# Rework of the first projection's loads and order, the planner's dependency and port model, the memory-key GEMM and the DMA scratch size

A Trainium2 kernel in Tile, reviewed for correctness before it was run.

## The reference

~~~python
import jax, jax.numpy as jnp
from jax import lax
import numpy as np
D_MODEL = 1024
BATCH = 1
SEQ = 512
DEPTH = 2
GRID_W = 64
HEAD_DIM = 64
NA_HEADS = (D_MODEL // 2) // HEAD_DIM
GQA_Q_HEADS = (D_MODEL // 2) // HEAD_DIM
GQA_KV_HEADS = GQA_Q_HEADS // 4
NA_KH_MAX = 8
NA_KW = 16
ROPE_THETA = 10000.0
Q_BLOCK = 128
NA_WIDTH = NA_HEADS * HEAD_DIM
GQA_WIDTH = GQA_Q_HEADS * HEAD_DIM
KV_WIDTH = GQA_KV_HEADS * HEAD_DIM
MIX_WIDTH = NA_WIDTH + GQA_WIDTH
IN_SPLITS = [NA_WIDTH, NA_WIDTH, NA_WIDTH, GQA_WIDTH, KV_WIDTH, KV_WIDTH]
IN_WIDTH = sum(IN_SPLITS)
IN_SPLIT_POINTS = [int(p) for p in np.cumsum(IN_SPLITS)[:-1]]
MEM_LEN = 256
MEM_HEADS = 4
MEM_HEAD_DIM = 128
MEM_WIDTH = MEM_HEADS * MEM_HEAD_DIM
D_FF = ((8 * D_MODEL // 3 + 127) // 128) * 128
CONV_W = 3
EPS = 1e-6
NEG_INF = -1e30
kernel_name = "hybrid_na_gqa_memxattn_convffn_encoder"
def rms_norm(x, g):
    x32 = x.astype(jnp.float32)
    y = x32 * lax.rsqrt(jnp.mean(x32 * x32, axis=-1, keepdims=True) + EPS)
    return (y * g.astype(jnp.float32)).astype(x.dtype)
def rope_tables(s):
    t = jnp.arange(s)
    pos = jnp.stack([t // GRID_W, t % GRID_W], axis=-1).astype(jnp.float32)
    n_f = HEAD_DIM // 4
    inv_freq = ROPE_THETA ** (-jnp.arange(n_f, dtype=jnp.float32) / n_f)
    ang = pos[:, :, None] * inv_freq
    return jnp.cos(ang), jnp.sin(ang)
def apply_axial_rope(x, cos, sin):
    b, s, h, dh = x.shape
    xr = x.astype(jnp.float32).reshape(b, s, h, 2, 2, dh // 4)
    x1, x2 = xr[..., 0, :], xr[..., 1, :]
    c = cos[None, :, None]
    sn = sin[None, :, None]
    out = jnp.stack([x1 * c - x2 * sn, x1 * sn + x2 * c], axis=-2)
    return out.reshape(b, s, h, dh).astype(x.dtype)
def neighbourhood_attention(q, k, v, rpb, rows):
    b, s, h, dh = q.shape
    kh = min(NA_KH_MAX, rows)
    q = q.reshape(b, rows, GRID_W, h, dh)
    k = k.reshape(b, rows, GRID_W, h, dh)
    v = v.reshape(b, rows, GRID_W, h, dh)
    r = jnp.arange(rows)
    row_start = jnp.clip(r - kh // 2, 0, rows - kh)
    row_idx = row_start[:, None] + jnp.arange(kh)[None, :]
    k_rows = k[:, row_idx]
    v_rows = v[:, row_idx]
    scores = jnp.einsum('brqhd,brikhd->bhrqik', q, k_rows,
                        preferred_element_type=jnp.float32) * (dh ** -0.5)
    c = jnp.arange(GRID_W)
    col_start = jnp.clip(c - NA_KW // 2, 0, GRID_W - NA_KW)
    col_valid = (c[None, :] >= col_start[:, None]) & (c[None, :] < col_start[:, None] + NA_KW)
    row_off = row_idx - r[:, None] + (NA_KH_MAX - 1)
    col_off = jnp.clip(c[None, :] - c[:, None], -(NA_KW - 1), NA_KW - 1) + (NA_KW - 1)
    bias = rpb[:, row_off[:, None, :, None], col_off[None, :, None, :]]
    scores = scores + bias[None].astype(jnp.float32)
    scores = jnp.where(col_valid[None, None, None, :, None, :], scores, NEG_INF)
    p = jax.nn.softmax(scores, axis=(-2, -1))
    o = jnp.einsum('bhrqik,brikhd->brqhd', p.astype(v.dtype), v_rows)
    return o.reshape(b, s, h * dh)
def gqa_block_attention(q, k, v):
    b, s, hq, dh = q.shape
    hkv = k.shape[2]
    g = hq // hkv
    nblk = s // Q_BLOCK
    qb = q.reshape(b, nblk, Q_BLOCK, hkv, g, dh).transpose(1, 0, 2, 3, 4, 5)
    scale = dh ** -0.5
    def one_block(qi):
        sc = jnp.einsum('bqkgd,bskd->bkgqs', qi, k, preferred_element_type=jnp.float32) * scale
        p = jax.nn.softmax(sc, axis=-1)
        return jnp.einsum('bkgqs,bskd->bqkgd', p.astype(v.dtype), v)
    o = lax.map(one_block, qb)
    return o.transpose(1, 0, 2, 3, 4, 5).reshape(b, s, hq * dh)
def hybrid_mixer(h, w_in, rpb, q_norm, k_norm, w_out, rows, cos, sin):
    b, s, _ = h.shape
    proj = h @ w_in
    na_q, na_k, na_v, g_q, g_k, g_v = jnp.split(proj, IN_SPLIT_POINTS, axis=-1)
    na_shape = (b, s, NA_HEADS, HEAD_DIM)
    na_out = neighbourhood_attention(na_q.reshape(na_shape), na_k.reshape(na_shape),
                                     na_v.reshape(na_shape), rpb, rows)
    g_q = apply_axial_rope(rms_norm(g_q.reshape(b, s, GQA_Q_HEADS, HEAD_DIM), q_norm), cos, sin)
    g_k = apply_axial_rope(rms_norm(g_k.reshape(b, s, GQA_KV_HEADS, HEAD_DIM), k_norm), cos, sin)
    g_v = g_v.reshape(b, s, GQA_KV_HEADS, HEAD_DIM)
    gqa_out = gqa_block_attention(g_q, g_k, g_v)
    return jnp.concatenate([na_out, gqa_out], axis=-1) @ w_out
def memory_cross_attention(h, mem_n, w_q, w_kv, w_o):
    b, s, _ = h.shape
    m = mem_n.shape[1]
    q = (h @ w_q).reshape(b, s, MEM_HEADS, MEM_HEAD_DIM)
    kv = (mem_n @ w_kv).reshape(b, m, 2, MEM_HEADS, MEM_HEAD_DIM)
    k, v = kv[:, :, 0], kv[:, :, 1]
    sc = jnp.einsum('bqhd,bmhd->bhqm', q, k, preferred_element_type=jnp.float32) * (MEM_HEAD_DIM ** -0.5)
    p = jax.nn.softmax(sc, axis=-1)
    o = jnp.einsum('bhqm,bmhd->bqhd', p.astype(v.dtype), v).reshape(b, s, MEM_WIDTH)
    return o @ w_o
def conv_ffn(h, w_up, conv_w, conv_b, w_down):
    u = h @ w_up
    up = jnp.pad(u, ((0, 0), (1, 1), (0, 0)))
    u = up[:, :-2] * conv_w[0] + up[:, 1:-1] * conv_w[1] + up[:, 2:] * conv_w[2] + conv_b
    gate, val = jnp.split(u, 2, axis=-1)
    return (jax.nn.silu(gate) * val) @ w_down
def setup_inputs(seed: int = 0) -> dict:
    key = jax.random.key(seed)
    ks = jax.random.split(key, 24)
    f32 = jnp.float32
    def normal(k, shape, scale):
        return jax.random.normal(k, shape, f32) * scale
    def gain(k, shape):
        return 1.0 + 0.02 * jax.random.normal(k, shape, f32)
    L = DEPTH
    return {
        "x": normal(ks[0], (BATCH, SEQ, D_MODEL), 1.0),
        "mem": normal(ks[1], (BATCH, MEM_LEN, D_MODEL), 1.0),
        "norm_mix": gain(ks[2], (L, D_MODEL)),
        "w_in": normal(ks[3], (L, D_MODEL, IN_WIDTH), D_MODEL ** -0.5),
        "na_rpb": normal(ks[4], (L, NA_HEADS, 2 * NA_KH_MAX - 1, 2 * NA_KW - 1), 0.1),
        "gqa_q_norm": gain(ks[5], (L, HEAD_DIM)),
        "gqa_k_norm": gain(ks[6], (L, HEAD_DIM)),
        "w_out": normal(ks[7], (L, MIX_WIDTH, D_MODEL), MIX_WIDTH ** -0.5),
        "norm_mem_q": gain(ks[8], (L, D_MODEL)),
        "norm_mem_kv": gain(ks[9], (L, D_MODEL)),
        "w_mem_q": normal(ks[10], (L, D_MODEL, MEM_WIDTH), D_MODEL ** -0.5),
        "w_mem_kv": normal(ks[11], (L, D_MODEL, 2 * MEM_WIDTH), D_MODEL ** -0.5),
        "w_mem_o": normal(ks[12], (L, MEM_WIDTH, D_MODEL), MEM_WIDTH ** -0.5),
        "norm_ffn": gain(ks[13], (L, D_MODEL)),
        "w_up": normal(ks[14], (L, D_MODEL, 2 * D_FF), D_MODEL ** -0.5),
        "conv_w": normal(ks[15], (L, CONV_W, 2 * D_FF), CONV_W ** -0.5),
        "conv_b": normal(ks[16], (L, 2 * D_FF), 0.02),
        "w_down": normal(ks[17], (L, D_FF, D_MODEL), D_FF ** -0.5),
        "norm_final": gain(ks[18], (D_MODEL,)),
    }
def reference(x, mem, norm_mix, w_in, na_rpb, gqa_q_norm, gqa_k_norm, w_out,
              norm_mem_q, norm_mem_kv, w_mem_q, w_mem_kv, w_mem_o,
              norm_ffn, w_up, conv_w, conv_b, w_down, norm_final):
    s = x.shape[1]
    rows = s // GRID_W
    cos, sin = rope_tables(s)
    for l in range(DEPTH):
        x = x + hybrid_mixer(rms_norm(x, norm_mix[l]), w_in[l], na_rpb[l],
                             gqa_q_norm[l], gqa_k_norm[l], w_out[l], rows, cos, sin)
        x = x + memory_cross_attention(rms_norm(x, norm_mem_q[l]), rms_norm(mem, norm_mem_kv[l]),
                                       w_mem_q[l], w_mem_kv[l], w_mem_o[l])
        x = x + conv_ffn(rms_norm(x, norm_ffn[l]), w_up[l], conv_w[l], conv_b[l], w_down[l])
    return rms_norm(x, norm_final)
_drawn_inputs = setup_inputs
def setup_inputs(seed=0):
    import zlib
    import numpy as np
    out = dict(_drawn_inputs(seed))
    spreads = {}
    factors = {'norm_mix': 8.0,
     'na_rpb': 3.788,
     'gqa_q_norm': 8.0,
     'gqa_k_norm': 8.0,
     'norm_mem_q': 8.0,
     'norm_mem_kv': 8.0,
     'conv_b': 2.692,
     'norm_final': 2.91}
    for name, (base, spread) in spreads.items():
        noise = np.random.default_rng([zlib.crc32(name.encode()), seed]).standard_normal(out[name].shape)
        drawn = base * np.exp(spread * noise) if base else spread * noise
        out[name] = __import__('jax').numpy.asarray(drawn.astype(out[name].dtype))
    for name, factor in factors.items():
        out[name] = (out[name] * factor).astype(out[name].dtype)
    return out
~~~

## The kernel before

This version passed the check below.

Parts that the change does not touch are left out, as marked.

~~~python
import re
from contextlib import ExitStack
import numpy as np
import concourse.bass as bass
import concourse.tile as tile
from concourse import mybir
from concourse.masks import make_identity
from concourse._compat import with_exitstack
F32 = mybir.dt.float32
F32R = mybir.dt.float32r
AF = mybir.ActivationFunctionType
ALU = mybir.AluOpType
AX = mybir.AxisListType
PSUM = bass.MemoryType.PSUM
DRAM = bass.MemoryType.DRAM
P = 128
S = 512
D = 1024
DEPTH = 2
GW = 64
ROWS = 8
NB = S // P
KC = D // P
HD = 64
MEMN = 256
MB = MEMN // P
D_FF = 2816
NF = D_FF // P
GROUPS = [(0, 8), (8, 7), (15, 7)]
EPS = 1e-6
BIG = 3.0e38
MASKED = -1.0e30
WIN = [0, 64, 192, 256]
WTYPE = [0, 1, 1, 2]
NA_ORDER = [("q", 0), ("k", 0), ("q", 1), ("k", 1), ("v", 0), ("q", 2), ("k", 2), ("q", 3), ("k", 3)]
G_MIX, G_MQ, G_MKV, G_FFN, CW, CB = 0, 8, 16, 24, 32, 32 + 6 * NF
NPAR = CB + 2 * NF
NA_FILL = 2050
GQA_FILL = [1850] * 16 + [3450, 2900, 2400, 2400]
MEM_FILL = [1, 1, 2, 2, 1, 3, 1, 3, 1, 3, 1]
N_ROWS = 3
LATE = 3600
N_RAW, N_W, AHEAD, AHEAD_HELD, N_WARM, N_LATE, N_FIRST = 2, 4, 2, 5, 6, 4, (12, 22)
ENGINES = range(5)
E_PE, E_ACT, E_DVE, E_POOL, E_SP = ENGINES
HANDOVER, BYTES_PER_NS, LANDING, IN_FLIGHT = 40.0, 230.0, 1450.0, 8
IN_PSUM = ("mm", "sc", "tr")
ASIDE = {"mm": 1, "r": 9, "t": 9, "s": 9}
PLANS = [((60.0, 300.0, 300.0, 300.0, 0.0), 300, margin, ASIDE, 3) for margin in (40.0, 80.0, 120.0)]
def columns(ap):
    n = 1
    for _, c in ap.ap[1:]:
        n *= c
    return n
def tag_of(tensor):
    return re.sub(r"(_\d+)+$", "", tensor.name)
class Step:
    __slots__ = ("i", "engine", "name", "call", "reads", "writes", "busy", "length", "moved", "shared", "needs", "frees",
                 "opens", "tiles")
    def __init__(self, i, engine, name, call, args, kwargs):
        self.i, self.engine, self.name, self.call = i, engine, name, (call, args, kwargs)
        self.reads, self.writes = [], []
        for n, a in [*enumerate(args), *kwargs.items()]:
            if hasattr(a, "tensor") or type(a).__name__ == "Tile":
                a = a if hasattr(a, "ap") and not callable(a.ap) else a[:]
                (self.writes if n in (0, "out", "accum_out") else self.reads).append(a)
        self.needs, self.frees, self.opens, self.tiles, self.moved = set(), set(), [], [], 0
        if name == "dma_start":
            self.busy = self.length = 450.0
            self.moved = 4
            for c in self.writes[0].shape:
                self.moved *= c
        elif name == "make_identity":
            self.busy = self.length = 1200.0
        else:
            self.busy, self.length = self.times()
        wide = [a for a in self.reads if columns(a) > 16]
        self.shared = engine == E_POOL or (
            engine == E_DVE and len(wide) > 1 and all(tag_of(a.tensor) not in IN_PSUM for a in wide))
    def times(self):
        n = max(columns(a) for a in (self.writes if self.engine == E_PE else self.reads + self.writes))
        if self.engine == E_PE:
            busy = max(110.0, (n + 32) / 2.4)
            if self.reads[0].dtype == F32 and self.name != "transpose":
                busy = 312.0 if n > 64 else 222.0
            return busy, busy + 170.0
        narrow = min(a.ap[0][1] for a in self.writes) < P
        if self.engine == E_ACT:
            busy = 68.0 + 0.805 * n if any(tag_of(a.tensor) in IN_PSUM for a in self.reads) else 85.0 + 0.855 * n
            busy += 105.0 * (n > 1) * sum(columns(a) == 1 for a in self.reads) + 93.0 * (len(self.writes) > 1)
            return busy + 110.0 * narrow, busy + 105.0 + 100.0 * (len(self.writes) > 1)
        wide = sum(columns(a) > 16 for a in self.reads)
        if self.engine == E_DVE:
            if self.name == "tensor_tensor_reduce":
                return 382.0, 540.0
# ... lines 96 to 106 left out
class Taped:
# ... lines 108 to 111 left out
    def matmul(self, out, lhsT, rhs, **k):
        n = 1
        for d in rhs.shape[1:]:
            n *= d
        self.ns += max(107.0, (n + 32) / 2.4)
        self.tape.take(self.engine, "matmul", self.calls.matmul, (out, lhsT, rhs), k)
class Tape:
    def __init__(self):
        self.steps, self.tag, self.users, self.opened = [], {}, {}, {}
        self.written, self.read = {}, {}
    def take(self, engine, name, call, args, kwargs):
        s = Step(len(self.steps), engine, name, call, args, kwargs)
        for a, w in [(a, False) for a in s.reads] + [(a, True) for a in s.writes]:
            if type(a.tensor).__name__ == "Tile":
                self.touch(s, a, w)
        s.needs.discard(s.i)
        for x in s.needs:
            self.steps[x].frees.add(s.i)
        self.steps.append(s)
    def touch(self, s, a, writes):
        t = a.tensor
        row = 1
        for d in t.shape[1:]:
            row *= d
        if t.name not in self.written:
            tag = self.tag[t.name] = tag_of(t)
            self.written[t.name] = np.full((-(-t.shape[0] // 32), row), -1, np.int32)
            self.read[t.name], self.users[t.name] = {}, []
            s.opens.append(t.name)
            self.opened.setdefault(tag, []).append(t.name)
        if t.name not in s.tiles:
            s.tiles.append(t.name)
            self.users[t.name].append(s.i)
            s.needs.add(self.users[t.name][0])
        last, readers = self.written[t.name], self.read[t.name]
        part = np.zeros(last.shape, bool)
        if self.tag[t.name] in IN_PSUM:
            part[:] = writes = True
        else:
            at = np.array([a.offset % row])
            for step, c in a.ap[1:]:
                at = (at[:, None] + (np.arange(c) * step)[None, :]).ravel()
            p = a.offset // row
            part[p // 32 : (p + a.ap[0][1] - 1) // 32 + 1, at] = True
        s.needs.update(int(x) for x in np.unique(last[part]) if x >= 0)
        if not writes:
            assert (last[part] >= 0).all(), f"{s.name} reads what is not written yet: {t.name}"
            readers[s.i] = readers[s.i] | part if s.i in readers else part
            return
        for x in list(readers):
            if x != s.i and (readers[x] & part).any():
                s.needs.add(x)
                readers[x] = readers[x] & ~part
                if not readers[x].any():
                    del readers[x]
        last[part] = s.i
    def due(self, start, rank):
        later = [[] for _ in self.steps]
        for tag, tiles in self.opened.items():
            tiles = sorted(tiles, key=lambda t: rank[self.users[t][0]])
            for a, b in zip(tiles, tiles[self.bufs.get(tag, len(tiles)) :]):
                first = self.users[b][0]
                for x in self.users[a]:
                    if rank[x] < rank[first]:
                        later[x].append(first)
        at, now = [0.0] * len(self.steps), 0.0
        by_rank = sorted(self.steps, key=lambda s: rank[s.i])
        for s in by_rank:
            if s.engine == E_PE:
                now = start[s.i]
            at[s.i] = now + 30000.0 * (s.engine != E_PE)
        for s in reversed(by_rank):
            long = HANDOVER + (s.busy + LANDING + s.moved / BYTES_PER_NS if s.moved else s.length)
            for x in s.frees:
                same = self.steps[x].engine == s.engine and not s.moved
                at[s.i] = min(at[s.i], at[x] - (s.busy if same else long))
            for x in later[s.i]:
                at[s.i] = min(at[s.i], at[x] - long)
        return at
    def run(self, due, rank, patience, ahead, margin=0.0, aside={}, order=None, rng=None):
        steps = self.steps
        todo = [len(s.needs) for s in steps]
        start, ready, free = [-1.0] * len(steps), [0.0] * len(steps), [0.0] * 5
        taken, open_to = [], [[] for _ in ENGINES]
        program = [[] for _ in ENGINES]
        for i in order or sorted(range(len(steps)), key=lambda i: rank[i]):
            program[steps[i].engine].append(i)
        head = [0] * 5
        slow = [1.0] * len(steps) if rng is None else [1.0 + 0.04 * rng.random() * (s.engine != E_PE) for s in steps]
        late = [margin] * len(steps) if rng is None else [80.0 * rng.random() for _ in steps]
        for s in steps:
            if not todo[s.i]:
                open_to[s.engine].append(s.i)
        slots = {tag: [0.0] * self.bufs.get(tag, len(o)) for tag, o in self.opened.items()}
        left = {t: len(u) for t, u in self.users.items()}
        waiting = {tag: sorted(o, key=lambda t: rank[self.users[t][0]]) for tag, o in self.opened.items()}
        ends = {}
        port = memory = 0.0
        flying = [0.0] * IN_FLIGHT
        def room(s):
            t = 0.0
            for x in s.opens:
                tag = self.tag[x]
                n = len(slots[tag])
                if not n or not order and x != waiting[tag][0] and (n <= aside.get(tag, n) or x not in waiting[tag][:5]):
                    return None
                t = max(t, min(slots[tag]))
            return t
        for _ in steps:
# ... lines 221 to 262 left out
            taken.append(i)
            open_to[s.engine].remove(i)
            for x in s.opens:
                tag = self.tag[x]
                slots[tag].remove(min(slots[tag]))
                waiting[tag].remove(x)
            for x in s.tiles:
                left[x] -= 1
                ends[x] = max(ends.get(x, 0.0), end)
                if not left[x]:
                    slots[self.tag[x]].append(ends[x] + HANDOVER)
            for x in s.frees:
                q = steps[x]
                same = q.engine == s.engine and not s.moved
                ready[x] = max(ready[x], t + (0.0 if s.engine == E_PE else busy) if same else end + HANDOVER)
                todo[x] -= 1
                if not todo[x]:
                    open_to[q.engine].append(x)
        return max(start), start, taken
    def plan(self, log=None):
        n = len(self.steps)
        best = None
        for patience, ahead, margin, aside, rounds in PLANS:
            rank, at, now = list(range(n)), [0.0] * n, 0.0
            for s in self.steps:
                at[s.i] = now
                now += s.busy * (s.engine == E_PE)
            for _ in range(rounds):
                r = self.run(self.due(at, rank), rank, patience, ahead, margin, aside)
                if r is None:
                    if log:
                        log("stuck")
                    break
                at = r[1]
                under = [self.run(None, rank, (0.0,) * 5, 0, order=r[2], rng=np.random.default_rng(k)) for k in range(3)]
                mean = sum(u[0] if u else 1e9 for u in under) / len(under)
                if log:
# ... lines 300 to 303 left out
    def play(self, tc):
# ... lines 305 to 308 left out
        for i in self.plan():
            call, args, kwargs = self.steps[i].call
            call(*args, **kwargs)
            while n < len(issued):
                if type(issued[n]).__name__ != "BassTilePoolBoundary":
                    if issued[n].engine in last:
                        tc.add_manual_dep(issued[n], last[issued[n].engine], follows, reason="planned")
# ... lines 316 to 339 left out
class Filler:
# ... lines 341 to 359 left out
    def finish(self):
# ... lines 361 to 365 left out
        self.late.flush()
def weave(n, steps, filler, quanta):
    last = max(st[0] for st in steps if st)
    for s in range(n + last):
# ... lines 370 to 376 left out
def encoder_kernel(ctx: ExitStack, tc: tile.TileContext, t: dict, out: bass.AP):
    nc = tc.nc
    tape = Tape()
    PE, ACT, DVE, POOL, SP = (
        Taped(tape, e, calls) for e, calls in zip(ENGINES, (nc.tensor, nc.scalar, nc.vector, nc.gpsimd, nc.sync)))
    late = Late(PE)
    cpool = ctx.enter_context(tc.tile_pool(name="cpool", bufs=1))
    xpool = ctx.enter_context(tc.tile_pool(name="xpool", bufs=1))
    wpool = ctx.enter_context(tc.tile_pool(name="wpool", bufs=N_W))
    rpool = ctx.enter_context(tc.tile_pool(name="rpool", bufs=21))
    tpool = ctx.enter_context(tc.tile_pool(name="tpool", bufs=14))
    spool = ctx.enter_context(tc.tile_pool(name="spool", bufs=24))
    psum = ctx.enter_context(tc.tile_pool(name="psum", bufs=2, space=PSUM))
    uid = [0]
    def nm(s):
        uid[0] += 1
        return f"{s}_{uid[0]}"
    def rtile(shape, dt=F32R):
        return rpool.tile([P, *shape], dt, tag="r", name=nm("r"), padded_shape=[P, *pad(shape)])
# ... lines 396 to 403 left out
    def tmp(shape=(S,)):
        return tpool.tile([P, *shape], F32, tag="t", name=nm("t"))
    def small(n):
        return spool.tile([P, n], F32, tag="s", name=nm("s"), padded_shape=[P, 16])
    def ps(tag, bufs):
        return psum.tile([P, S], F32, tag=tag, name=nm(tag), bufs=bufs)
# ... lines 410 to 415 left out
    def raw_tile():
# ... lines 417 to 419 left out
        else:
            raw = wpool.tile([P, nk, ncol], F32, tag="raw", name=nm("raw"), bufs=N_RAW)
# ... lines 422 to 427 left out
    def emit_split(act=ACT, cuts=2):
# ... lines 429 to 436 left out
        else:
            hi = wpool.tile([P, nk, ncol], F32R, tag="hi", name=nm("hi"))
            lo = wpool.tile([P, nk, ncol], F32R, tag="lo", name=nm("lo"))
# ... lines 440 to 443 left out
        ready.append((hi, lo))
    def get_w(key, ahead=AHEAD):
        n = done[0]
        assert plan[n][0] == key, (plan[n][0], key)
# ... lines 448 to 459 left out
        return w
    def cols(key, w, k0, nk, c0, ncol, eng="P"):
        src = w[k0 * P : (k0 + nk) * P, c0 : c0 + ncol].rearrange("(k p) c -> p k c", p=P)
        plan.append((key, [(lambda r: r, src)], nk, ncol, eng))
    def plan_up(l, j):
        cols(("up", j, 0), t["w_up"][l], 0, KC, P * j, P)
        cols(("up", j, 1), t["w_up"][l], 0, KC, D_FF + P * j, P)
    def plan_down(l, g):
        for m in range(KC):
            held = l + 1 == DEPTH and g + 1 == len(GROUPS) and m >= 2
            cols(("down", g, m), t["w_down"][l], *GROUPS[g], P * m, P, "Pr" if held else "P")
    def plan_wide(name, w, c0, eng="PPPP"):
        for kq in range(4):
            cols((name, kq), w, 2 * kq, 2, c0, 512, eng[kq])
    def plan_layer(l):
        w_in, w_out = t["w_in"][l], t["w_out"][l]
        for n, p in NA_ORDER:
            if n == "v":
                plan_wide("v", w_in, 1024, "DPDP")
            else:
                eng = {("q", 0): "D", ("k", 0): "D", ("q", 1): "Dx"}.get((n, p), "P") if l == 0 else "P"
                cols((n, p), w_in, 0, KC, (0 if n == "q" else 512) + P * p, P, eng)
        for kh in range(2):
            cols(("gkv", kh), w_in, 4 * kh, 4, 2048, 256)
        plan_wide("gq", w_in, 1536)
        for mp in range(4):
            cols(("outn", mp), w_out, 0, 4, 256 * mp, 256, "P")
        for m in range(4):
            cols(("memk", m), t["w_mem_kv"][l], 0, KC, P * m, P)
        plan_wide("memv", t["w_mem_kv"][l], 512)
        for mp in range(4):
            c = slice(256 * mp, 256 * mp + 256)
            plan.append((("outg", 0, mp), [
                (lambda r: r[0:64], w_out[512:768, c].rearrange("(k p) c -> p k c", p=64)),
                (lambda r: r[64:128], w_out[768:1024, c].rearrange("(k p) c -> p k c", p=64)),
# ... lines 495 to 507 left out
    def get_wide(name):
        return [get_w((name, kq), min(AHEAD, 3 - kq)) for kq in range(4)]
    def mm3(ps, ah, al, bh, bl, start, stop):
        PE.matmul(ps, ah, bh, start=start, stop=False)
        PE.matmul(ps, ah, bl, start=False, stop=False)
        PE.matmul(ps, al, bh, start=False, stop=stop)
    def gemm_T(ps, w, ops, ks, first, last, c=slice(0, P)):
        wh, wl = w
        for k in ks:
            mm3(ps, wh[:, k, c], wl[:, k, c], *ops[k], k == first, k == last)
    xT = [xpool.tile([P, S], F32, tag=f"x{c}", name=f"xT{c}") for c in range(KC)]
    par = cpool.tile([P, DEPTH, NPAR], F32, name="par")
    ones = cpool.tile([P, 1], F32, name="ones")
    DVE.memset(ones, 1.0)
    FIRST = [0, (0, 0, 2), 1, (1, 0, 2), 2, (0, 2, 4), 3, (1, 2, 4), (2, 0, 4), 4, (0, 4, 8), 5, (1, 4, 8), (2, 4, 8), 6, 7]
    ACT.dma_start(par[:, 0, 0:8], t["par"][:, 0, 0:8])
    first_loads = []
    for n in FIRST:
        if isinstance(n, int):
            SP.dma_start(xT[n], t["xT"][n * P : (n + 1) * P, :])
            continue
        u, k0, k1 = n
        if u == len(first_loads):
            first_loads.append(raw_tile())
        raw, loads = first_loads[u]
        (ACT if u < 2 and k0 == 0 else SP).dma_start(raw[:, k0:k1], loads[0][1][:, k0:k1])
    ACT.copy(small(1), ones)
    qkg = cpool.tile([P, DEPTH, 2, HD], F32, name="qkg")
    gfin = cpool.tile([P, KC], F32, name="gfin")
    geps = cpool.tile([P, 2, NB], F32, name="geps")
    def load_parameters():
        SP.dma_start(par[:, 0, 8:], t["par"][:, 0, 8:])
        SP.dma_start(par[:, 1], t["par"][:, 1])
        SP.dma_start(qkg, t["qkg"])
        SP.dma_start(gfin, t["gfin"])
    ident = cpool.tile([P, P], F32, name="ident")
    tape.take(E_POOL, "make_identity", lambda out: make_identity(nc, out), (ident[:],), {})
    mhalf = cpool.tile([P, 16], F32, name="mhalf")
    DVE.memset(mhalf, -0.5)
    def rsqrt(src, n, scale, factor=1.0):
        v = small(n)
        DVE.tensor_scalar(v, src, scale * factor, EPS * factor, op0=ALU.mult, op1=ALU.add)
        r = small(n)
        POOL.tensor_tensor(r, v, mhalf[:, :n], op=ALU.pow)
        return r, v
    def row_rep(rstd, n, tag, bufs, copy):
        pr = ps_t()
        for b in range(n):
            PE.matmul(pr[:, b * P : (b + 1) * P], rstd[:, b : b + 1].to_broadcast([P, P]), ident,
                      start=True, stop=True)
        rep = tpool.tile([P, n * P], F32, tag=tag, name=nm(tag), bufs=bufs)
        copy(rep, pr[:, : n * P])
        return rep, pr[:, : n * P]
    class Norm:
        def __init__(self, gcol=None, l=None, cols=slice(0, S)):
            self.gcol, self.l, self.acc, self.last, self.cols, self.n = gcol, l, None, None, cols, cols.stop - cols.start
            if gcol is not None:
                self.hi, self.lo = [xpool.tile([P, KC, S], F32R, tag="xg", name=nm("xg"), bufs=2) for _ in range(2)]
                self.ops = [(self.hi[:, c, :], self.lo[:, c, :]) for c in range(KC)]
        def close(self, c, pm):
            DVE.tensor_add(pm, pm, xT[c])
            DVE.tensor_copy(xT[c], pm)
            self.operand(c, src=pm)
            self.square(c)
        def operand(self, c, act=ACT, src=None, dve=DVE, hi_only=False, lo_only=False):
            src = xT[c] if src is None else src
            g = par[:, self.l, self.gcol + c : self.gcol + c + 1]
            hi, lo = self.ops[c]
            if not lo_only:
                act.activation(hi, src, AF.Copy, scale=g)
            if not hi_only:
                dve.scalar_tensor_tensor(lo, src, g, f(hi), op0=ALU.mult, op1=ALU.subtract)
        def square(self, c, act=ACT, eng=None):
            sq = tmp((self.n,))
            act.activation(sq, xT[c][:, self.cols], AF.Square)
            eng = eng or (POOL if self.gcol is not None and c < KC - 1 else DVE)
            if self.acc is None:
                self.acc = sq
            elif c == KC - 1 and self.gcol is None:
                self.last = sq
            elif c == 1:
                acc = tmp((self.n,))
                eng.tensor_add(acc, self.acc, sq)
                self.acc = acc
            else:
                eng.tensor_add(self.acc, self.acc, sq)
        def stat(self, factor=1.0):
            nb = self.n // P
# ... lines 596 to 607 left out
        def spread(self, copy=ACT.copy):
            self.rep, self.psum = row_rep(self.rstd, self.n // P, "rep", 1, copy)
    def split_psum(hi, lo, ps, scale=None):
        if scale is None:
            ACT.copy(hi, ps)
            DVE.tensor_sub(lo, ps, f(hi))
        else:
            ACT.mul(hi, ps, scale)
            DVE.scalar_tensor_tensor(lo, ps, scale, f(hi), op0=ALU.mult, op1=ALU.subtract)
    def normalise(e, sums, col, eng=DVE):
        eng.tensor_scalar(e, e, sums[:, col : col + 1], 1.0, op0=ALU.mult, op1=ALU.mult)
    def split_out(o32):
        hi, lo = rpair()
        ACT.copy(hi, o32)
        POOL.tensor_sub(lo, o32, f(hi))
        return hi, lo
    def load_mem():
        raw = [rtile((4, MEMN), F32) for _ in range(2)]
        for i in range(2):
            SP.dma_start(raw[i], t["memT"][i * 512 : (i + 1) * 512, :].rearrange("(k p) n -> p k n", p=P))
        return raw
    mops = []
    def memory_prepare(l):
        mops.clear()
        raw = load_mem()
        yield
        for c in range(KC):
            if c % 2 == 0:
                mg = rtile((2, 2, MEMN))
            g = par[:, l, G_MKV + c : G_MKV + c + 1]
            hi, lo = mg[:, 0, c % 2, :], mg[:, 1, c % 2, :]
            src = raw[c // 4][:, c % 4, :]
            ACT.activation(hi, src, AF.Copy, scale=g)
            DVE.scalar_tensor_tensor(lo, src, g, f(hi), op0=ALU.mult, op1=ALU.subtract)
            mops.append((hi, lo))
            if c % 2 == 1:
                yield
    mem_rstd = cpool.tile([P, MB], F32, name="mem_rstd")
    mem_rep = cpool.tile([P, MEMN], F32, name="mem_rep")
    def mem_stat():
        acc = None
        for i in range(KC // 2):
            sq = tmp((2, MEMN))
            SP.dma_start(sq, t["memT"][i * 256 : (i + 1) * 256, :].rearrange("(k p) n -> p k n", p=P))
            yield
            ACT.activation(sq, sq, AF.Square)
# ... lines 654 to 660 left out
        for b in range(MB):
            PE.matmul(pv[:, b : b + 1], acc[:, 0, b * P : (b + 1) * P], ones, start=True, stop=True)
        v = small(MB)
        DVE.tensor_scalar(v, pv[:, 0:MB], 1.0 / D, EPS, op0=ALU.mult, op1=ALU.add)
        POOL.tensor_tensor(mem_rstd, v, mhalf[:, :MB], op=ALU.pow)
        yield
        pr = ps_t()
        for b in range(MB):
            PE.matmul(pr[:, b * P : (b + 1) * P], mem_rstd[:, b : b + 1].to_broadcast([P, P]), ident,
                      start=True, stop=True)
        ACT.copy(mem_rep, pr[:, :MEMN])
        yield
    warm = ps_t()
    for _ in range(N_WARM):
        PE.matmul(warm[:, 0:P], ident, ident, start=True, stop=True)
    nn = Norm(G_MIX, 0)
    for n in FIRST:
        if isinstance(n, int):
            nn.operand(n, ACT, dve=DVE, hi_only=n == 0)
            continue
        u, k0, k1 = n
        if u == len(ready):
            if plan[u][4][1:] == "r":
                ready.append((rtile((KC, P)), rtile((KC, P))))
            else:
                ready.append(tuple(wpool.tile([P, KC, P], F32R, tag=tag, name=nm(tag)) for tag in ("hi", "lo")))
        raw, (hi, lo) = raws[u], ready[u]
        k = slice(k0, k1)
        if (u, k0) == (0, 0):
            DVE.tensor_copy(hi[:, k], raw[:, k])
        else:
            ACT.copy(hi[:, k], raw[:, k])
        DVE.tensor_sub(lo[:, k], raw[:, k], f(hi)[:, k])
        if (u, k0) == (0, 0):
            nn.operand(0, lo_only=True, dve=DVE)
        if k1 == KC:
            raws[u] = None
    for c in range(KC):
        nn.square(c, ACT, DVE)
    for l in range(DEPTH):
        xg = nn.ops
        mix = nn
        bias = [None] * 4
        def load_bias(p):
            bias[p] = [rtile((4, 256), F32) for _ in range(2)]
            for j in range(2):
                SP.dma_start(bias[p][j][:, 0:3, :], t["bias"][l, 2 * p + j])
        def project_first():
            w, pms = {}, {}
            for u, k0, k1 in ((0, 0, 2), (1, 0, 2), (0, 2, 4), (1, 2, 4), (2, 0, 4), (0, 4, 6),
                              (1, 4, 6), (2, 4, 6), (0, 6, 8), (1, 6, 8), (2, 6, 8)):
                if u not in w:
                    w[u], pms[u] = get_w(NA_ORDER[u]), ps_s() if u < 2 else ps_mm()
                if (u, k0) == (0, 0):
                    continue
                if (u, k0) == (1, 0):
                    for v, a, b, k in ((0, 0, 0, 0), (0, 1, 0, 0), (0, 0, 0, 1), (0, 0, 1, 0), (1, 0, 0, 0), (1, 0, 0, 1),
                                       (0, 1, 0, 1), (0, 0, 1, 1), (1, 0, 1, 0), (1, 0, 1, 1), (1, 1, 0, 0), (1, 1, 0, 1)):
                        PE.matmul(pms[v], w[v][a][:, k], xg[k][b], start=(a, b, k) == (0, 0, 0), stop=False)
                    continue
                gemm_T(pms[u], w[u], xg, range(k0, k1), 0, KC - 1)
            load_bias(0)
            load_parameters()
            mix.stat()
            def evict():
                mix.spread(DVE.tensor_copy)
                for u in range(3):
                    split_qk(*NA_ORDER[u], pms[u])
            late(0.7, evict)
            yield
        qk, held = {}, []
        def project_qk(n, p):
            w = get_w((n, p))
            pm = ps_mm() if p else ps_s()
            for k in range(0, KC, 2):
                gemm_T(pm, w, xg, range(k, k + 2), 0, KC - 1)
                if k + 2 < KC:
                    yield
# ... lines 739 to 963 left out
        def gqa_turn_q(b, tq):
            tr = ps_t()
            for i in range(4):
                PE.transpose(tr[:, i * P : (i + 1) * P], tq[:, i * P : (i + 1) * P], ident)
            gq[b] = rtile((2, 4, P))
            split_q(tr.rearrange("p (i n) -> p i n", i=4), gq[b])
        ga, gpt = {}, {}
        def gqa_scores(u):
            i, b = divmod(u, NB)
            sc = [ps_s() for _ in range(2)]
            for j in range(2):
                for part in range(2):
                    PE.matmul(sc[j], gq[b][:, j, i], gk[j][:, part], start=part == 0, stop=part == 1)
            nmx, sums = small(2), small(2)
            es = []
            for j in range(2):
                c, h = slice(j, j + 1), slice(2 * i + j, 2 * i + j + 1)
                DVE.tensor_reduce(nmx[:, c], sc[j], axis=AX.X, op=ALU.max, negate=True)
                DVE.tensor_mul(nmx[:, c], nmx[:, c], gr[b][:, h])
                e = tmp()
                ACT.activation(e, sc[j], AF.Exp, bias=nmx[:, c], scale=gr[b][:, h], accum_out=sums[:, c])
                es.append(e)
            ga[u] = es, sums
        def gqa_normalise(u):
            es, sums = ga[u]
# ... lines 989 to 992 left out
        def gqa_transpose_p(u):
            es = ga.pop(u)
            i, b = divmod(u, NB)
            if b == 0:
                ws = [xpool.tile([P, KC, S], F32R, tag="xg", name=nm("xg"), bufs=2) for _ in range(2)]
# ... lines 998 to 1028 left out
        def out_na():
            yield lambda: parts[3] is not None
            for m in range(KC):
# ... lines 1032 to 1039 left out
                yield
        def close_rows(n, ops, ready, norm):
            w, rows = [], []
            yield lambda: ready(1)
# ... lines 1044 to 1054 left out
            def begin(m):
                if m // 2 == len(w):
                    w.append(get_w(("outg", 0, m // 2)))
                rows.append((ps_mm(), w[m // 2], slice(P * (m % 2), P * (m % 2) + P)))
                gemm_T(*rows[m][:2], ops, range(3), 0, 3, rows[m][2])
            begin(n)
            for m in range(KC):
                if m == len(rows):
                    begin(m)
                pm, ws, c = rows[m]
                gemm_T(pm, ws, ops, [3], 0, 3, c)
                norm.close(m, pm)
        memk, memv = [], []
        def memory_keys():
            yield lambda: len(mops) == KC
            for h in range(4):
                if h % 2 == 0:
                    kt = rtile((2, 2, MEMN))
                    memk.extend((kt[:, i, 0, :], kt[:, i, 1, :]) for i in range(2))
                pm = ps_mm()[:, :MEMN]
                w = get_w(("memk", h))
                gemm_T(pm, w, mops, range(0, 4), 0, KC - 1)
                yield
                gemm_T(pm, w, mops, range(4, 8), 0, KC - 1)
                u = tmp((MEMN,))
                DVE.tensor_mul(u, pm, mem_rep)
                ACT.copy(memk[h][0], u)
                DVE.tensor_sub(memk[h][1], u, f(memk[h][0]))
                yield
        def memory_values():
            w = get_wide("memv")
            memv.extend(rpair() for _ in range(MB))
            for b in range(MB):
                pm = ps_mm()
                bs = slice(b * P, b * P + P)
                for k in range(KC):
                    wh, wl = (v[:, k % 2, :] for v in w[k // 2])
                    mm3(pm, mops[k][0][:, bs], mops[k][1][:, bs], wh, wl, k == 0, k == KC - 1)
                    if k % 2 == 1 and k + 1 < KC:
                        yield
                split_psum(*memv[b], pm, mem_rstd[:, b : b + 1])
                yield
        if l > 0:
            load_bias(0)
        units = [project_v() if n == "v" else project_qk(n, p) for n, p in NA_ORDER]
        nns = []
        attn_fill = Filler(
# ... lines 1102 to 1286 left out
        def down_last(g):
# ... lines 1288 to 1290 left out
            def scale(half, m):
                xc = xT[m][:, 256 * half : 256 * half + 256]
                DVE.tensor_scalar(xc, xc, gfin[:, m : m + 1], 1.0, op0=ALU.mult, op1=ALU.mult)
            def finish(norm, last=False):
                norm.spread()
                y = [rtile((4, 256), F32) for _ in range(2)]
# ... lines 1297 to 1361 left out
def _bias_index():
    q = np.arange(P)
    k = np.arange(256)
    ro = (k % ROWS)[None, :] - (q % ROWS)[:, None] + ROWS - 1
    ci = np.empty((P, 3, 256), np.int64)
    for y, (q0, k0) in enumerate(((0, 0), (16, 8), (48, 32))):
        qc, kc = q0 + q // ROWS, k0 + k // ROWS
        s0 = np.clip(qc - 8, 0, GW - 16)[:, None]
        dc = kc[None, :] - qc[:, None]
        ci[:, y] = np.where((kc >= s0) & (kc < s0 + 16), dc + 15, 31)
    return np.broadcast_to(ro[:, None, :], ci.shape), ci
def kernel(**inputs):
    import concourse.bacc as bacc
    from concourse.bass_utils import run_bass_kernel_spmd
    a = {k: np.ascontiguousarray(v) for k, v in inputs.items()}
    L = DEPTH
    def chunks(v):
        return v.reshape(L, -1, P).transpose(2, 0, 1)
    order = _head_order()
    arrays = {
        "xT": a["x"].reshape(ROWS, GW, D).transpose(2, 1, 0).reshape(D, S),
        "memT": a["mem"].reshape(MEMN, D).T,
        "par": np.concatenate(
            [chunks(a[n]) for n in ("norm_mix", "norm_mem_q", "norm_mem_kv", "norm_ffn")]
            + [chunks(a["conv_w"][:, i]) for i in range(3)] + [chunks(a["conv_b"])], axis=2),
        "gfin": a["norm_final"].reshape(KC, P).T,
        "rope": _rope_tables(),
        "qkg": np.broadcast_to(np.stack([a[n][:, order] for n in ("gqa_q_norm", "gqa_k_norm")], axis=1), (P, L, 2, HD)),
    }
    rpb = np.pad(a["na_rpb"], ((0, 0), (0, 0), (0, 0), (0, 1)), constant_values=MASKED)
    ro, ci = _bias_index()
    arrays["bias"] = rpb[:, :, ro, ci]
    arrays["w_in"] = a["w_in"][:, :, _in_order()]
    for n in ("w_out", "w_mem_q", "w_mem_kv", "w_mem_o", "w_up", "w_down"):
        arrays[n] = a[n]
    arrays = {f"in_{n}": np.ascontiguousarray(v) for n, v in arrays.items()}
    nc = bacc.Bacc("TRN2", target_bir_lowering=False, num_devices=1)
    t = {n[3:]: nc.dram_tensor(n, v.shape, mybir.dt.from_np(v.dtype), kind="ExternalInput").ap() for n, v in arrays.items()}
    out = nc.dram_tensor("out_0", (D, S), F32, kind="ExternalOutput").ap()
    with tile.TileContext(nc, schedule_with_timeline_sim=True) as tc:
        encoder_kernel(tc, t, out)
    r = run_bass_kernel_spmd(nc, [arrays], core_ids=[0])
    y = r.results[0]["out_0"]
    return np.ascontiguousarray(y.reshape(D, GW, ROWS).transpose(2, 1, 0)).reshape(1, S, D)
~~~

## The change

The change aims to start the first three projections sooner. The layer-0 mix gain rides as a 513th column of each `xT` chunk, weights arrive in two-chunk pieces interleaved with `xT`, and all three raw weight tiles are kept out of the two-slot `raw` tag. The planner stops treating a tile's first user as something later users must wait to finish: they only follow its start, and its model of the Vector/GpSimd shared port is refined. Memory keys use one 512-column matmul over the hi and lo halves, plus a 256-column correction. The DMA scratch is cut to make SBUF room.

~~~diff
--- before.py
+++ after.py
@@ -44,8 +44,10 @@
 ENGINES = range(5)
 E_PE, E_ACT, E_DVE, E_POOL, E_SP = ENGINES
 HANDOVER, BYTES_PER_NS, LANDING, IN_FLIGHT = 40.0, 230.0, 1450.0, 8
 IN_PSUM = ("mm", "sc", "tr")
+TWO_INPUTS = ("tensor_add", "tensor_sub", "tensor_mul", "tensor_tensor", "scalar_tensor_tensor")
+FAST = ("tensor_scalar", "tensor_copy")
 ASIDE = {"mm": 1, "r": 9, "t": 9, "s": 9}
 PLANS = [((60.0, 300.0, 300.0, 300.0, 0.0), 300, margin, ASIDE, 3) for margin in (40.0, 80.0, 120.0)]
 def columns(ap):
     n = 1
@@ -55,17 +57,18 @@
 def tag_of(tensor):
     return re.sub(r"(_\d+)+$", "", tensor.name)
 class Step:
     __slots__ = ("i", "engine", "name", "call", "reads", "writes", "busy", "length", "moved", "shared", "needs", "frees",
-                 "opens", "tiles")
+                 "after", "leads", "opens", "tiles")
     def __init__(self, i, engine, name, call, args, kwargs):
         self.i, self.engine, self.name, self.call = i, engine, name, (call, args, kwargs)
         self.reads, self.writes = [], []
         for n, a in [*enumerate(args), *kwargs.items()]:
             if hasattr(a, "tensor") or type(a).__name__ == "Tile":
                 a = a if hasattr(a, "ap") and not callable(a.ap) else a[:]
                 (self.writes if n in (0, "out", "accum_out") else self.reads).append(a)
-        self.needs, self.frees, self.opens, self.tiles, self.moved = set(), set(), [], [], 0
+        self.needs, self.frees, self.after, self.leads = set(), set(), set(), set()
+        self.opens, self.tiles, self.moved = [], [], 0
         if name == "dma_start":
             self.busy = self.length = 450.0
             self.moved = 4
             for c in self.writes[0].shape:
@@ -73,11 +76,12 @@
         elif name == "make_identity":
             self.busy = self.length = 1200.0
         else:
             self.busy, self.length = self.times()
-        wide = [a for a in self.reads if columns(a) > 16]
+        ends = self.reads[:: max(1, len(self.reads) - 1)] if name in TWO_INPUTS else self.reads[:1] + self.writes
         self.shared = engine == E_POOL or (
-            engine == E_DVE and len(wide) > 1 and all(tag_of(a.tensor) not in IN_PSUM for a in wide))
+            engine == E_DVE and (name in TWO_INPUTS or name in FAST and columns(self.writes[0]) > 4)
+            and all(tag_of(a.tensor) not in IN_PSUM for a in ends))
     def times(self):
         n = max(columns(a) for a in (self.writes if self.engine == E_PE else self.reads + self.writes))
         if self.engine == E_PE:
             busy = max(110.0, (n + 32) / 2.4)
@@ -124,10 +128,13 @@
         for a, w in [(a, False) for a in s.reads] + [(a, True) for a in s.writes]:
             if type(a.tensor).__name__ == "Tile":
                 self.touch(s, a, w)
         s.needs.discard(s.i)
+        s.after -= s.needs | {s.i}
         for x in s.needs:
             self.steps[x].frees.add(s.i)
+        for x in s.after:
+            self.steps[x].leads.add(s.i)
         self.steps.append(s)
     def touch(self, s, a, writes):
         t = a.tensor
         row = 1
@@ -141,9 +148,9 @@
             self.opened.setdefault(tag, []).append(t.name)
         if t.name not in s.tiles:
             s.tiles.append(t.name)
             self.users[t.name].append(s.i)
-            s.needs.add(self.users[t.name][0])
+            s.after.add(self.users[t.name][0])
         last, readers = self.written[t.name], self.read[t.name]
         part = np.zeros(last.shape, bool)
         if self.tag[t.name] in IN_PSUM:
             part[:] = writes = True
@@ -184,14 +191,16 @@
             long = HANDOVER + (s.busy + LANDING + s.moved / BYTES_PER_NS if s.moved else s.length)
             for x in s.frees:
                 same = self.steps[x].engine == s.engine and not s.moved
                 at[s.i] = min(at[s.i], at[x] - (s.busy if same else long))
+            for x in s.leads:
+                at[s.i] = min(at[s.i], at[x])
             for x in later[s.i]:
                 at[s.i] = min(at[s.i], at[x] - long)
         return at
     def run(self, due, rank, patience, ahead, margin=0.0, aside={}, order=None, rng=None):
         steps = self.steps
-        todo = [len(s.needs) for s in steps]
+        todo = [len(s.needs) + len(s.after) for s in steps]
         start, ready, free = [-1.0] * len(steps), [0.0] * len(steps), [0.0] * 5
         taken, open_to = [], [[] for _ in ENGINES]
         program = [[] for _ in ENGINES]
         for i in order or sorted(range(len(steps)), key=lambda i: rank[i]):
@@ -277,8 +286,13 @@
                 ready[x] = max(ready[x], t + (0.0 if s.engine == E_PE else busy) if same else end + HANDOVER)
                 todo[x] -= 1
                 if not todo[x]:
                     open_to[q.engine].append(x)
+            for x in s.leads:
+                ready[x] = max(ready[x], t)
+                todo[x] -= 1
+                if not todo[x]:
+                    open_to[steps[x].engine].append(x)
         return max(start), start, taken
     def plan(self, log=None):
         n = len(self.steps)
         best = None
@@ -476,9 +490,9 @@
         for n, p in NA_ORDER:
             if n == "v":
                 plan_wide("v", w_in, 1024, "DPDP")
             else:
-                eng = {("q", 0): "D", ("k", 0): "D", ("q", 1): "Dx"}.get((n, p), "P") if l == 0 else "P"
+                eng = {("q", 0): "Dx", ("k", 0): "Dx", ("q", 1): "Dx"}.get((n, p), "P") if l == 0 else "P"
                 cols((n, p), w_in, 0, KC, (0 if n == "q" else 512) + P * p, P, eng)
         for kh in range(2):
             cols(("gkv", kh), w_in, 4 * kh, 4, 2048, 256)
         plan_wide("gq", w_in, 1536)
@@ -514,31 +528,30 @@
     def gemm_T(ps, w, ops, ks, first, last, c=slice(0, P)):
         wh, wl = w
         for k in ks:
             mm3(ps, wh[:, k, c], wl[:, k, c], *ops[k], k == first, k == last)
-    xT = [xpool.tile([P, S], F32, tag=f"x{c}", name=f"xT{c}") for c in range(KC)]
+    xg0 = [xpool.tile([P, S + 1], F32, tag=f"x{c}", name=f"xT{c}") for c in range(KC)]
+    xT = [x[:, 0:S] for x in xg0]
     par = cpool.tile([P, DEPTH, NPAR], F32, name="par")
     ones = cpool.tile([P, 1], F32, name="ones")
     DVE.memset(ones, 1.0)
-    FIRST = [0, (0, 0, 2), 1, (1, 0, 2), 2, (0, 2, 4), 3, (1, 2, 4), (2, 0, 4), 4, (0, 4, 8), 5, (1, 4, 8), (2, 4, 8), 6, 7]
-    ACT.dma_start(par[:, 0, 0:8], t["par"][:, 0, 0:8])
+    FIRST = [0, (0, 0), (1, 0), (2, 0), 1, 2, (0, 2), (1, 2), (2, 2), 3, 4, (0, 4), (1, 4), (2, 4), 5, 6, (0, 6), (1, 6), (2, 6), 7]
     first_loads = []
     for n in FIRST:
         if isinstance(n, int):
-            SP.dma_start(xT[n], t["xT"][n * P : (n + 1) * P, :])
+            SP.dma_start(xg0[n], t["xT"][n * P : (n + 1) * P, :])
             continue
-        u, k0, k1 = n
+        u, k0 = n
         if u == len(first_loads):
             first_loads.append(raw_tile())
         raw, loads = first_loads[u]
-        (ACT if u < 2 and k0 == 0 else SP).dma_start(raw[:, k0:k1], loads[0][1][:, k0:k1])
+        (ACT if u < 2 and k0 == 0 else SP).dma_start(raw[:, k0 : k0 + 2], loads[0][1][:, k0 : k0 + 2])
     ACT.copy(small(1), ones)
     qkg = cpool.tile([P, DEPTH, 2, HD], F32, name="qkg")
     gfin = cpool.tile([P, KC], F32, name="gfin")
     geps = cpool.tile([P, 2, NB], F32, name="geps")
     def load_parameters():
-        SP.dma_start(par[:, 0, 8:], t["par"][:, 0, 8:])
-        SP.dma_start(par[:, 1], t["par"][:, 1])
+        SP.dma_start(par, t["par"])
         SP.dma_start(qkg, t["qkg"])
         SP.dma_start(gfin, t["gfin"])
     ident = cpool.tile([P, P], F32, name="ident")
     tape.take(E_POOL, "make_identity", lambda out: make_identity(nc, out), (ident[:],), {})
@@ -570,9 +583,9 @@
             self.operand(c, src=pm)
             self.square(c)
         def operand(self, c, act=ACT, src=None, dve=DVE, hi_only=False, lo_only=False):
             src = xT[c] if src is None else src
-            g = par[:, self.l, self.gcol + c : self.gcol + c + 1]
+            g = par[:, self.l, self.gcol + c : self.gcol + c + 1] if self.l or self.gcol != G_MIX else xg0[c][:, S : S + 1]
             hi, lo = self.ops[c]
             if not lo_only:
                 act.activation(hi, src, AF.Copy, scale=g)
             if not hi_only:
@@ -625,11 +638,12 @@
         raw = [rtile((4, MEMN), F32) for _ in range(2)]
         for i in range(2):
             SP.dma_start(raw[i], t["memT"][i * 512 : (i + 1) * 512, :].rearrange("(k p) n -> p k n", p=P))
         return raw
-    mops = []
+    mops, both = [], []
     def memory_prepare(l):
         mops.clear()
+        both.clear()
         raw = load_mem()
         yield
         for c in range(KC):
             if c % 2 == 0:
@@ -639,8 +653,9 @@
             src = raw[c // 4][:, c % 4, :]
             ACT.activation(hi, src, AF.Copy, scale=g)
             DVE.scalar_tensor_tensor(lo, src, g, f(hi), op0=ALU.mult, op1=ALU.subtract)
             mops.append((hi, lo))
+            both.append(mg[:, :, c % 2, :])
             if c % 2 == 1:
                 yield
     mem_rstd = cpool.tile([P, MB], F32, name="mem_rstd")
     mem_rep = cpool.tile([P, MEMN], F32, name="mem_rep")
@@ -677,24 +692,21 @@
     for n in FIRST:
         if isinstance(n, int):
             nn.operand(n, ACT, dve=DVE, hi_only=n == 0)
             continue
-        u, k0, k1 = n
+        u, k0 = n
         if u == len(ready):
-            if plan[u][4][1:] == "r":
-                ready.append((rtile((KC, P)), rtile((KC, P))))
-            else:
-                ready.append(tuple(wpool.tile([P, KC, P], F32R, tag=tag, name=nm(tag)) for tag in ("hi", "lo")))
+            ready.append(tuple(wpool.tile([P, KC, P], F32R, tag=tag, name=nm(tag)) for tag in ("hi", "lo")))
         raw, (hi, lo) = raws[u], ready[u]
-        k = slice(k0, k1)
+        k = slice(k0, k0 + 2)
         if (u, k0) == (0, 0):
             DVE.tensor_copy(hi[:, k], raw[:, k])
         else:
             ACT.copy(hi[:, k], raw[:, k])
         DVE.tensor_sub(lo[:, k], raw[:, k], f(hi)[:, k])
         if (u, k0) == (0, 0):
             nn.operand(0, lo_only=True, dve=DVE)
-        if k1 == KC:
+        if k0 + 2 == KC:
             raws[u] = None
     for c in range(KC):
         nn.square(c, ACT, DVE)
     for l in range(DEPTH):
@@ -705,21 +717,13 @@
             bias[p] = [rtile((4, 256), F32) for _ in range(2)]
             for j in range(2):
                 SP.dma_start(bias[p][j][:, 0:3, :], t["bias"][l, 2 * p + j])
         def project_first():
-            w, pms = {}, {}
-            for u, k0, k1 in ((0, 0, 2), (1, 0, 2), (0, 2, 4), (1, 2, 4), (2, 0, 4), (0, 4, 6),
-                              (1, 4, 6), (2, 4, 6), (0, 6, 8), (1, 6, 8), (2, 6, 8)):
-                if u not in w:
-                    w[u], pms[u] = get_w(NA_ORDER[u]), ps_s() if u < 2 else ps_mm()
-                if (u, k0) == (0, 0):
-                    continue
-                if (u, k0) == (1, 0):
-                    for v, a, b, k in ((0, 0, 0, 0), (0, 1, 0, 0), (0, 0, 0, 1), (0, 0, 1, 0), (1, 0, 0, 0), (1, 0, 0, 1),
-                                       (0, 1, 0, 1), (0, 0, 1, 1), (1, 0, 1, 0), (1, 0, 1, 1), (1, 1, 0, 0), (1, 1, 0, 1)):
-                        PE.matmul(pms[v], w[v][a][:, k], xg[k][b], start=(a, b, k) == (0, 0, 0), stop=False)
-                    continue
-                gemm_T(pms[u], w[u], xg, range(k0, k1), 0, KC - 1)
+            w = [get_w(NA_ORDER[u]) for u in range(3)]
+            pms = [ps_s(), ps_s(), ps_mm()]
+            for k in range(KC):
+                for u in range(3):
+                    gemm_T(pms[u], w[u], xg, [k], 0, KC - 1)
             load_bias(0)
             load_parameters()
             mix.stat()
             def evict():
@@ -978,9 +982,9 @@
             es = []
             for j in range(2):
                 c, h = slice(j, j + 1), slice(2 * i + j, 2 * i + j + 1)
                 DVE.tensor_reduce(nmx[:, c], sc[j], axis=AX.X, op=ALU.max, negate=True)
-                DVE.tensor_mul(nmx[:, c], nmx[:, c], gr[b][:, h])
+                DVE.tensor_scalar(nmx[:, c], nmx[:, c], gr[b][:, h], 1.0, op0=ALU.mult, op1=ALU.mult)
                 e = tmp()
                 ACT.activation(e, sc[j], AF.Exp, bias=nmx[:, c], scale=gr[b][:, h], accum_out=sums[:, c])
                 es.append(e)
             ga[u] = es, sums
@@ -1070,15 +1074,19 @@
             for h in range(4):
                 if h % 2 == 0:
                     kt = rtile((2, 2, MEMN))
                     memk.extend((kt[:, i, 0, :], kt[:, i, 1, :]) for i in range(2))
-                pm = ps_mm()[:, :MEMN]
-                w = get_w(("memk", h))
-                gemm_T(pm, w, mops, range(0, 4), 0, KC - 1)
-                yield
-                gemm_T(pm, w, mops, range(4, 8), 0, KC - 1)
+                pm = ps_mm().rearrange("p (n m) -> p n m", n=2)
+                wh, wl = get_w(("memk", h))
+                for k in range(KC):
+                    PE.matmul(pm, wh[:, k], both[k], start=k == 0, stop=False)
+                    PE.matmul(pm[:, 0], wl[:, k], mops[k][0], start=False, stop=k == KC - 1)
+                    if k == 3:
+                        yield
                 u = tmp((MEMN,))
-                DVE.tensor_mul(u, pm, mem_rep)
+                DVE.tensor_copy(u, pm[:, 1])
+                DVE.tensor_add(u, pm[:, 0], u)
+                DVE.tensor_mul(u, u, mem_rep)
                 ACT.copy(memk[h][0], u)
                 DVE.tensor_sub(memk[h][1], u, f(memk[h][0]))
                 yield
         def memory_values():
@@ -1378,9 +1386,9 @@
     def chunks(v):
         return v.reshape(L, -1, P).transpose(2, 0, 1)
     order = _head_order()
     arrays = {
-        "xT": a["x"].reshape(ROWS, GW, D).transpose(2, 1, 0).reshape(D, S),
+        "xT": np.concatenate([a["x"].reshape(ROWS, GW, D).transpose(2, 1, 0).reshape(D, S), a["norm_mix"][0][:, None]], axis=1),
         "memT": a["mem"].reshape(MEMN, D).T,
         "par": np.concatenate(
             [chunks(a[n]) for n in ("norm_mix", "norm_mem_q", "norm_mem_kv", "norm_ffn")]
             + [chunks(a["conv_w"][:, i]) for i in range(3)] + [chunks(a["conv_b"])], axis=2),
@@ -1394,9 +1402,9 @@
     arrays["w_in"] = a["w_in"][:, :, _in_order()]
     for n in ("w_out", "w_mem_q", "w_mem_kv", "w_mem_o", "w_up", "w_down"):
         arrays[n] = a[n]
     arrays = {f"in_{n}": np.ascontiguousarray(v) for n, v in arrays.items()}
-    nc = bacc.Bacc("TRN2", target_bir_lowering=False, num_devices=1)
+    nc = bacc.Bacc("TRN2", target_bir_lowering=False, num_devices=1, dynamic_dma_scratch_size=1024)
     t = {n[3:]: nc.dram_tensor(n, v.shape, mybir.dt.from_np(v.dtype), kind="ExternalInput").ap() for n, v in arrays.items()}
     out = nc.dram_tensor("out_0", (D, S), F32, kind="ExternalOutput").ap()
     with tile.TileContext(nc, schedule_with_timeline_sim=True) as tc:
         encoder_kernel(tc, t, out)
~~~

## The check

The check is the build for the chip, then a run in the instruction-level simulator with its race detector on. The run must end, and the outputs must be finite and agree with the reference within bounds. The ways it can end:

A. it passes
B. a data race: two accesses to the same memory (SBUF, PSUM or DRAM) that nothing orders, a PSUM bank conflict among them
C. a semaphore race: a wait that different increments can meet, or an increment or clear that is not ordered with a wait and can change what the wait sees
D. deadlock or hang: instructions wait on each other for ever, whether the build finds the cycle, the simulator stops, or the run times out
E. NaN or inf turns up in an output or on the way
F. wrong values: finite, but they differ from the reference by more than the check allows
G. a read of memory that was never written or still holds another tile's data, or an access out of bounds
H. the build refuses the kernel: no space, an operand or instruction that the hardware rules do not allow, or a check of the builder such as low-precision accumulation
I. the chip stops the program with an error

## The review, before the run

**Memory-key PSUM group (least trusted).** `pm` is one bank viewed as `[P, 2, 256]`.
- At k=0, `PE.matmul(pm, wh[:, k], both[k], start=k == 0, stop=False)` writes all 512 columns with the start flag. Every column's written-bit is therefore set before any accumulation.
- `pm[:, 0]` gathers wh·hi and wl·hi, and `pm[:, 1]` gathers wh·lo. Their sum is the same three terms that `mm3` formed.
- `both[k]` is `mg[:, :, c % 2, :]`: two runs of 256 at step 512, hi first, matching `mops`. The moving size is 512, which is the limit.
- The only `stop=True` falls on `pm[:, 0]`, so no closing matmul covers `pm[:, 1]`. The Trainium skill (PSUM page) says the last flag has no effect on hardware and that clearing works on the whole bank. Only a tool that tracked open groups by column would object.
- The evacuation reads one PSUM operand per instruction: copy of `pm[:, 1]`, add of `pm[:, 0]` with `u`, then multiply by `mem_rep`. That respects the one-PSUM-input rule for VectorE.
- There are still two yields per head. `both` is cleared and filled together with `mops`, so the gate `len(mops) == KC` covers it.

**Gain column.** `xg0[c]` is `[P, 513]`, and one DMA fills all of it from the concatenated `(D, 513)` array.
- Row `n*P+p` carries `norm_mix[0][n*P+p]`, the same value as `par[p, 0, n]`.
- Updates go through `xT[c] = x[:, 0:S]`, so column 512 is never overwritten.
- The condition `self.l or self.gcol != G_MIX` selects it for layer 0's mix norm only.
- Tape bookkeeping uses row 513. The gain's offset of 512 gives partition 0, column 512, which is correct.

**Parameters.** The whole of `par` is now loaded in `load_parameters`. The only earlier reader was layer 0's mix gain, which has moved to `xg0`. The tape also asserts against a read before a write.

**First loads.** `FIRST` covers chunk pairs 0, 2, 4 and 6 for each of three units and all eight `xT` chunks.
- Each split reads a piece loaded earlier, and `raws[u]` is dropped at `k0 + 2 == KC`.
- The three hi/lo pairs fit in `N_W = 4`. None of the three entries ends in "r", so the removed branch was dead here.
- The "Dx" path already served `("q", 1)`, though its allocation line is not shown. If it uses an `r` tile, three of 21 slots are held briefly. A private one-slot tag would instead have to hold three live tiles.

**project_first.** Each bank receives k = 0..7 in order, with start at 0 and stop at 7. The three PSUM tiles have the same tags as before. Calling `get_w` earlier may tape a fifth hi/lo tile before unit 0's matmuls. The planner's `room` delays that opener without blocking other ready work.

**Planner.**
- `after` excludes `needs`, `todo` counts both sets, and each is decremented once. The taken order stays topological, and an opener precedes every other user of its tile.
- Slots in the plan are granted along that same linear order, so engine order and slot order agree and no cycle forms.
- Real data waits still come from Tile, so starting a disjoint writer earlier in the plan removes no synchronisation.
- PSUM accesses remain totally chained through `part[:] = writes = True`.
- `shared` affects only the cost model.

**GQA maximum scaling.** `tensor_scalar` with a `[P, 1]` fp32 pointer times 1.0 equals the old multiply. `normalise` already uses this form.

**Space.** Eight tiles grow by 4 bytes plus padding, while the scratch shrinks to 1024 bytes. All visible DMAs issue from SP or ACT. The Trainium skill (DMA page) says only GpSimd-issued transfers use the descriptor rings. A hidden GpSimd DMA or a minimum-size check would be the exception.

**Numerics.** Only the summation order differs, in fp32.

Chances: A 78%, B 3%, C 1%, D 6%, E 1%, F 3%, G 2%, H 5%, I 1%.

Forecast: A.

## The result

The version passed the check. It also gave the right result on a Trainium2 chip.

## Which parts matter

Each of these was run through the same check:

- the change without its part at lines 527 to 574 (from `SP.dma_start(xT[n], t["xT"][n * P : (n + 1) * P, :])`) of the kernel before: was refused by the build ("ValueError: not enough values to unpack (expected 3, got 2) /   line 1411, in kernel: encoder_kernel(tc, t, out) /   line 543, in encoder_kernel: u, k0, k1 = n")
- the change without its part at lines 709 to 1398 (from `w, pms = {}, {}`) of the kernel before: was refused by the build ("AssertionError: in_.size() = 65536, out.size() = 65664 in_.shape = (128, 512), out.shape = (128, 513) /   line 1414, in kernel: encoder_kernel(tc, t, out) /   line 1356, in encoder_kernel: tape.play(tc)")

## Why

The version passes because, as far as the printed code shows, each memory-key group starts its bank once over all its columns, the gain column is not overwritten, and the array, tile and loop changes agree with one another.

**Memory-key bank.** `PE.matmul(pm, wh[:, k], both[k], start=k == 0, stop=False)` is the first write of the group, and it covers all 512 columns. Every column's written-bit is set at k=0, so the narrow matmul into `pm[:, 0]` and all later matmuls accumulate. `both[k]` lays hi at columns 0–255 and lo at 256–511. The two halves therefore hold wh·hi + wl·hi and wh·lo, which are the three terms of `mm3`.

A start flag on the narrow matmul at k=0 would have broken this. It would overwrite wh·hi in `pm[:, 0]` and clear the bits of the whole bank, as the Trainium skill's PSUM page states. The wide matmul at k=1 would then overwrite the first wh·lo term in `pm[:, 1]`. On the chip the numbers would be finite and wrong.

**Evacuation.** `DVE.tensor_copy(u, pm[:, 1])` followed by `DVE.tensor_add(u, pm[:, 0], u)` reads one PSUM tensor per instruction. Adding the two halves directly would give VectorE two PSUM inputs. The same page says the second is then read as zeros without an error, which would lose wh·lo.

**Gain column.** One load fills `xg0[n]`, gain included, from rows of width 513. All later writes go through `xT = [x[:, 0:S] for x in xg0]`, so column 512 survives until layer 0's mix norm reads it. The choice `if self.l or self.gcol != G_MIX else` sends layer 1 and the other norms back to `par`. Without the `self.l` test, layer 1 would scale by layer 0's gain.

The second run with a part left out shows that the array and the tile are tied. With the part from line 709 to 1398 restored, `in_xT` is 512 wide again and the build refuses: `in_.shape = (128, 512), out.shape = (128, 513)`.

**Parameters.** `SP.dma_start(par, t["par"])` now comes after layer 0's first operands have been taped. This is safe because those operands no longer read `par`. The tape's assertion "reads what is not written yet" guards any other early reader.

**First loads.** `FIRST` holds two-element entries, and both loops unpack `u, k0 = n` and take `k0 : k0 + 2`. The first run with a part left out keeps the new list with the old loading loop, and stops with "not enough values to unpack (expected 3, got 2)".

**Planner.** Users of a tile now follow the start of its first user through `after`, while true overlaps stay in `needs`. `todo` starts at `len(s.needs) + len(s.after)`. The sets are disjoint because of `s.after -= s.needs | {s.i}`, and each edge is removed once, through `frees` or `leads`. Counting `after` without the new `leads` loop would leave steps that never open. Dropping the edge altogether would let a user be played before the step that opens the slot. For PSUM tiles `part[:] = writes = True` still chains every access.

**What is not settled.** Both runs with a part left out stop in the build because the pieces no longer match. Neither isolates the memory-key GEMM, the planner, the "Dx" raw tiles or the smaller scratch. No run shows whether SBUF would still fit without `dynamic_dma_scratch_size=1024`. The slips described above are not run. The allocation behind "Dx", the body of `get_w` and the selection loop in `run` are left out, so their safety rests only on the pass and the chip result.

## On a chip

The version also gave the right result on a Trainium2 chip, so correctness there rests on that result. The PSUM page cited above says the chip raises no error when accumulation flags are misused, so only a comparison such as this one could close that point. Nothing shown measures whether the new order is faster, or whether the planner's port model matches the chip.

## The review in hindsight

The forecast was right. The part it trusted least, the memory-key bank, was worked through correctly: "Every column's written-bit is therefore set before any accumulation", followed by the check that each VectorE instruction reads a single PSUM operand. The pass also closes its remaining doubt there, since ending the group with `stop=True` on `pm[:, 0]` alone was accepted.

Some suspicions were left open rather than closed by a line. The review says "If it uses an `r` tile" about the raw tiles and "may tape a fifth hi/lo tile" about `get_w`; the code that would decide both is left out above. "Eight tiles grow by 4 bytes plus padding, while the scratch shrinks to 1024 bytes" is a direction, not a budget. It also takes the unit of `dynamic_dma_scratch_size` for granted, so the claim that space suffices was supported only once the build accepted the kernel.

## What to carry to other kernels

When two results are accumulated at the same time in one PSUM bank and the same quadrants, and the kernel does not instead memset the region to 0 on VectorE and leave the start flag off every matmul (trn2 only), find the first matmul issued there, check that only it carries the start flag, and check that every column is written before it is accumulated. Then count the PSUM tensor inputs of each VectorE instruction that empties the bank, because on the chip, as the PSUM page says, VectorE reads a second one as zeros without an error. When a value is packed into an extra column of an array, change the host array, the tile and its load together, and when the entries of a load list change shape, change every loop that unpacks them: each run with a part left out failed in the build on one of these two mismatches.
